# A change to a kernel

A Trainium2 kernel in raw Bass. Each change is traced through the code before it is run; then its result is given, and at the end why.

## The inputs

From the reference program:

~~~python
D_MODEL = 1024
BATCH = 1
SEQ = 512
DEPTH = 1
GLA_HEADS = 4
GLA_DK = 128
GLA_DV = 128
GLA_RANK = 16
GLA_TAU = 16.0
GLA_CHUNK = 64
CONV_CH = D_MODEL // 2
CONV_K = 3
SWA_Q_HEADS = 8
SWA_KV_HEADS = 2
SWA_HEAD_DIM = 64
SWA_WINDOW = 128
D_FF = 2816
FFN_CONV_K = 3
N_BRANCH = 3
EPS = 1e-6
MIX_SIZES = (
    GLA_HEADS * GLA_DK,
    GLA_HEADS * GLA_DK,
    GLA_HEADS * GLA_DV,
    GLA_HEADS * GLA_DV,
    GLA_RANK,
    CONV_CH,
    CONV_CH,
    CONV_CH,
    SWA_Q_HEADS * SWA_HEAD_DIM,
    SWA_KV_HEADS * SWA_HEAD_DIM,
    SWA_KV_HEADS * SWA_HEAD_DIM,
    N_BRANCH * D_MODEL,
)
D_IN_TOTAL = sum(MIX_SIZES)
N_META = 16
D_MIX = 2 * D_MODEL
HG_WIDTH = D_MIX // 2
HG_DK = 128
HG_HEADS = HG_WIDTH // 128
HG_DV = HG_WIDTH // HG_HEADS
HG_KEY = HG_HEADS * HG_DK
HG_CHUNK = 16
M2_WIDTH = D_MIX - HG_WIDTH
M2_HEADDIM = 64
M2_HEADS = M2_WIDTH // M2_HEADDIM
M2_STATE = 128
M2_GROUPS = 2
M2_HPG = M2_HEADS // M2_GROUPS
M2_GN = M2_GROUPS * M2_STATE
M2_CONV = 4
def setup_inputs(seed=0):
    out = dict(first_inputs(seed))
    for name, value in second_inputs(seed + 1).items():
        if name != "x":
            out[name + "_2"] = value
    return out
def setup_inputs(seed=0):
    import zlib
    import numpy as np
    out = dict(_drawn_inputs(seed))
    spreads = {}
    factors = {'gla_b_alpha': 8.0,
     'gla_norm_g': 7.108,
     'swa_sinks': 8.0,
     'g_ffn': 3.373,
     'hg_lb_logits_2': 8.0,
     'hg_norm_w_2': 3.248,
     'm2_conv_b_2': 3.42,
     'm2_d_2': 2.761,
     'ffn_conv_b_2': 4.798}
    for name, (base, spread) in spreads.items():
        noise = np.random.default_rng([zlib.crc32(name.encode()), seed]).standard_normal(out[name].shape)
        drawn = base * np.exp(spread * noise) if base else spread * noise
        out[name] = jnp.asarray(drawn.astype(out[name].dtype))
    for name, factor in factors.items():
        out[name] = (out[name] * factor).astype(out[name].dtype)
    return out
~~~

## The kernel

This version passes the check below. Parts that the changes do not touch are left out, as marked.

~~~python
from contextlib import ExitStack
import numpy as np
import concourse.bass as bass
from concourse import mybir
ALU = mybir.AluOpType
ACT = mybir.ActivationFunctionType
AXX = mybir.AxisListType.X
F32 = mybir.dt.float32
F32R = mybir.dt.float32r
I32 = mybir.dt.int32
P = 128
D = 1024
KD = D // P
SEQ = 512
META = 16
T2 = META + SEQ
BLK = 128
NBLK = SEQ // BLK
BANK = 512
EPS = 1e-6
GLA_H, GLA_C, GLA_RANK, GLA_TAU = 4, 64, 16, 16.0
SWA_G, SWA_T, SWA_HD, SWA_W = 2, 4, 64, 128
CONV_T = 4
FF = 2816
# ... lines 25 to 30 stand in the diff
PER = 8
RAW = 3
# ... lines 33 to 42 stand in the diff
        o[name] = at
        at += n
    full("ga", 0, "w_in", o["ga"])
# ... lines 46 to 63 left out
    hq, hf, hi, hg, mz, mx, mb, mc, dt = 0, 1024, 2048, 3072, 4096, 5120, 6144, 6400, 6656
    for h in range(HG_H):
# ... lines 66 to 68 left out
        full("hg", h, "w_in_2", hg + h * P)
    full("dt", 0, "w_in_2", dt)
    for g in range(M2_G):
# ... lines 72 to 85 stand in the diff
    for m in range(KD):
        full("down2", m, "ffn_w_down_2", m * P, "a", FT)
    return groups, first2
GROUPS, FIRST2 = plan()
NG = len(GROUPS)
# ... lines 91 to 95 left out
GROUP_OF = {(k, i): n for n, (k, i, _) in enumerate(GROUPS)}
# ... lines 97 to 112 left out
def columns(g):
    kind = GROUPS[g][0]
    if g < FIRST2 or kind == "down2":
        return META, T2
    return (USED, T2) if kind in ("oh", "om", "up2") else (0, T2)
# ... lines 118 to 125 left out
PCOL, NPAR = {}, 0
# ... lines 127 to 130 left out
    PCOL[_name] = NPAR
    NPAR += _n
def schedule():
    after = {g: [] for g in range(NG)}
    def put(kind, idx, *what):
        after[GROUP_OF[(kind, idx)]].extend(what)
# ... lines 137 to 143 left out
    for h in range(HG_H):
        at = [(k, h + 1) for k in names] if h + 1 < HG_H else tail
# ... lines 146 to 150 left out
        after[g].sort(key=lambda s: s[0] == "prep")
    put("sq", 3, ("swa_v", 0))
    for n in range(SWA_G * NBLK):
        put("gate", (n, 0), ("swa_a", n))
# ... lines 155 to 177 stand in the diff
        steps.extend(after[g])
    return steps
STEPS = schedule()
NORMS = ["g_mix", "g_ffn", "norm1", "norm2", "final"]
TILE_NO = {}
for _kind, _i in STEPS:
# ... lines 184 to 191 stand in the diff
                "up": [("a", _j[0])] if _k == "up" and _j[1] else [],
                "up2": [("a2", _j[0])] if _k == "up2" and _j[1] else []}.get(_k, [])
    for _t in _new:
# ... lines 195 to 201 left out
def program(nc, weights, xT, metaT, params, consts, cmask, w_alpha, outT):
    with ExitStack() as ctx:
# ... lines 204 to 207 left out
        ps = ctx.enter_context(nc.psum_tensor("ps", [P, 8, BANK], F32))
        pf = ps[:].rearrange("p b n -> p (b n)")
        h_res = sb("h_res", [P, KD, T2])
# ... lines 211 to 217 left out
        ones = sb("ones", [P, P])
# ... lines 219 to 221 left out
        full = sb("full", [P, 2, T2])
        ident = cst[:, 0:128]
        dist = cst[:, 128:384]
        seg16 = cst[:, 416:416 + T2]
        seg128 = cst[:, 416 + T2:416 + 2 * T2]
        below = msk[:, P:2 * P]
        seg64 = cst[:, 416 + 2 * T2:416 + 2 * T2 + SEQ]
        def pc(name, i=0, rows=P):
            return par[0:rows, PCOL[name] + i:PCOL[name] + i + 1]
        def carve(arena):
            at = [0]
            def take(*shape, at_=None):
                n = int(np.prod(shape))
                a = at[0] if at_ is None else at_
                at[0] = max(at[0], a + n)
                v = arena[:, a:a + n]
                if len(shape) == 2:
                    v = v.rearrange("p (a b) -> p a b", b=shape[1])
                if len(shape) == 3:
                    v = v.rearrange("p (a b c) -> p a b c", b=shape[1], c=shape[2])
                return v
# ... lines 243 to 259 left out
        v_hi = sb("v_hi", [P, KD, T2], F32R, s3)
        v_lo = sb("v_lo", [P, KD, T2], F32R, s3)
# ... lines 262 to 264 left out
        take, at = carve(arena1[:, :])
# ... lines 266 to 284 left out
        take, at = carve(arena2[:, :])
# ... lines 286 to 298 left out
        lb, lb1 = take(HG_H), take(HG_H)
        fs1, qs1 = take(T2), take(T2)
# ... lines 301 to 309 stand in the diff
        m_al = take(2, NBLK, at_=10 * T2 + 2 * NBLK * M2_H + 2 * M2_H + 8)
        m_dte = take(2, NBLK, at_=10 * T2 + 2 * NBLK * M2_H + 2 * M2_H + 24)
# ... lines 312 to 314 left out
        m_y = take(M2_T, T2, at_=o2)
# ... lines 316 to 321 left out
        m_x = take(2, T2, at_=o2)
        o2 += 2 * T2
        m_er = take(2, T2, at_=o2)
        o2 += 2 * T2
        m_at = take(2, NBLK, BLK, at_=o2)
        m_atm = take(2, META, at_=o2 + 8 * BLK)
        o2 += 8 * BLK + 2 * META
# ... lines 329 to 335 stand in the diff
        assert max(o2, hg_end) <= N3, (o2, hg_end, N3)
        par_in, meta_in, alpha_in = sem("par_in"), sem("meta_in"), sem("alpha_in")
# ... lines 338 to 347 left out
        tile_lo = sem("tile_lo")
        act_part, silu_ok, f_ok = sem("act_part"), sem("silu_ok"), sem("f_ok")
        negb_ok, lbd_ok, lbe_ok, lb_ok = sem("negb_ok"), sem("lbd_ok"), sem("lbe_ok"), sem("lb_ok")
        pa_ok, sp_ok, cum_ok, exp_ok, ready = (sem(x) for x in ("pa_ok", "sp_ok", "cum_ok", "exp_ok", "ready"))
        sc_turned, sc_ok = sem("scores_turned"), sem("scores_ok")
        st_a, st_b, st_c, st_d = sem("st_a"), sem("st_b"), sem("st_c"), sem("st_d")
        attn_ok, tok_ok, state_ok, o_ok, r_ok = (sem(x) for x in ("attn_ok", "tok_ok", "state_ok", "o_ok", "r_ok"))
        sw_s, sw_m, sw_e, sw_p, sw_t, sw_pt, sw_o = (sem(f"swa_{x}") for x in
                                                     ("scores", "max", "exp", "prob", "turned", "probT", "out"))
# ... lines 357 to 363 stand in the diff
            return pf[0:rows, base_of(g):base_of(g) + c1 - c0]
        def product_done(eng, g):
            eng.wait_ge(unit_end, group_end(g))
        def evacuated(eng, g):
            eng.wait_ge(acc_free[slot_of(g)], TURN[g] + 1)
        def sums(which):
            c0, c1 = norm_columns(which)
            first = 7 * BANK if c1 - c0 <= BANK else 7 * BANK - (c1 - c0) // 2
            return first, c1 - c0
# ... lines 373 to 380 stand in the diff
        def _(sp):
            x_v = xT.rearrange("(k p) t -> p k t", p=P)
            for k in range(0, KD, 2):
                sp.dma_start(h_res[:, k:k + 2, META:T2], x_v[:, k:k + 2, :]).then_inc(x_in[k // 2], 16)
            sp.dma_start(par[:, :], params).then_inc(par_in, 16)
            for s in range(SLABS):
                if s >= RAW:
                    sp.wait_ge(w_lo_ok, s - RAW + 1)
                n = min(PER, len(UNITS) - PER * s) * UNIT
                sp.dma_start(w_raw[:, s % RAW, 0:n], weights[s, :, 0:n]).then_inc(w_in[s % RAW], 16)
                if s == 0:
                    sp.dma_start(cst[:, :], consts).then_inc(par_in, 16)
                    sp.dma_start(msk[:, :], cmask).then_inc(par_in, 16)
                    sp.dma_start(wal[0:GLA_RANK, :], w_alpha).then_inc(alpha_in, 16)
                    sp.dma_start(h_res[:, :, 0:META], metaT.rearrange("(k p) t -> p k t", p=P)).then_inc(meta_in, 16)
            out_v = outT.rearrange("(k p) t -> p k t", p=P)
            for k in range(KD):
                sp.wait_ge(out_ok, k + 1)
                sp.dma_start(out_v[:, k, :], h_res[:, k, META:T2]).then_inc(out_done, 16)
            sp.wait_ge(out_done, 16 * KD)
        @block.gpsimd
        def _(pool):
            def slab(s):
                n = min(PER, len(UNITS) - PER * s) * UNIT
                pool.wait_ge(w_hi_ok, s + 1)
                nc.gpsimd.tensor_tensor(w_lo[:, s % SPL, 0:n], w_raw[:, s % RAW, 0:n], w_hi[:, s % SPL, 0:n],
                                        ALU.subtract).then_inc(w_lo_ok, 1)
            def ssm_gate(t):
                if t % 4 == 0:
                    return
                pool.wait_ge(ssm_sem["sq"], t + 1)
# ... lines 412 to 418 stand in the diff
                    until = min(SLABS, (FIRST_UNIT[i + 1] - 1) // PER + AHEAD + 1)
                    for s in range(done, until):
# ... lines 421 to 425 left out
        def _(pe):
            def mm(out, lhsT, rhs, start=True, stop=True):
                return nc.tensor.matmul(out, lhsT, rhs, start=start, stop=stop)
            def turn(out, x):
                k = x.shape[0]
                return nc.tensor.transpose(out, x, ident[0:k, 0:k])
            def group(g):
                kind, idx, units = GROUPS[g]
                c0, c1 = columns(g)
                if TURN[g]:
                    evacuated(pe, [k for k in range(g) if slot_of(k) == slot_of(g)][-1])
# ... lines 437 to 443 stand in the diff
                    s, w = u // PER, UNIT * (u % PER)
                    if n == 0 or u % PER == 0:
                        pe.wait_ge(w_lo_ok, s + 1)
                    if op == "u":
# ... lines 448 to 450 left out
                        pe.wait_ge(u_lo_ok, KD * NORMS.index(which) + i + 1)
                    elif op[0] == "y":
# ... lines 453 to 455 left out
                        else:
                            pe.wait_ge(tile_lo, TILE_NO[("y", 4 * int(op[1]) + i)])
                    elif op == "m":
                        hi, lo = m_hi[:, i, :], m_lo[:, i, :]
                        pe.wait_ge(tile_lo, TILE_NO[("m", i)])
# ... lines 461 to 474 left out
            def norm(which):
# ... lines 476 to 494 left out
            def head_a(n):
# ... lines 496 to 504 left out
                for b in range(NBLK):
                    at = b * BLK
# ... lines 507 to 538 left out
            def head_c(n):
                gla = n < GLA_H
                vt, at_, st, qz = (g_vtok, g_attn, g_state, g_qZ) if gla else (h_vtok, h_attnT, h_state, qz2)
# ... lines 542 to 565 left out
            def swa_a(n):
# ... lines 567 to 573 left out
                c0 = SWA_W if b == 0 else 0
                for i in range(2):
                    for g in range(SWA_G):
                        lo = slice(SWA_HD * g, SWA_HD * (g + 1))
                        col = (4 + g) * BANK + 256 * i
# ... lines 579 to 581 left out
            def swa_b(n):
# ... lines 583 to 586 left out
                for t in range(SWA_T):
                    for j in range(1 if b == 0 else 0, 2):
                        col = 6 * BANK + 256 * t + BLK * j
                        last = turn(pf[:, col:col + BLK], s_P[:, t, j * BLK:(j + 1) * BLK])
                last.then_inc(sw_t, 1)
            def swa_c(n):
# ... lines 593 to 596 left out
                for i in range(2):
                    js = range(1 if b == 0 else 0, 2)
                    at = (2 * th + i) * BLK
# ... lines 600 to 602 left out
                            last = mm(ps[lo, 3, at:at + BLK], s_vtok[:, b - 1 + j, lo], s_PT[:, 2 * g + i, j, :],
                                      start=(j == js[0]), stop=(j == 1))
                last.then_inc(sw_o, 1)
# ... lines 606 to 630 stand in the diff
                    pe.wait_ge(S["bt"], M2_G)
                    pe.wait_ge(S["cb"], M2_G)
# ... lines 633 to 644 stand in the diff
            def ssm_b(t):
                g = t // 4
                pe.wait_ge(S["xt"], t + 1)
# ... lines 648 to 650 left out
                last.then_inc(S["B"], 1)
            def ssm_c(t):
                pe.wait_ge(S["state"], t + 1)
                pe.wait_ge(S["attn"], t + 1)
# ... lines 655 to 660 left out
                        mm(out[i], m_st[:, b, rows], m_er[:, i, META + b * BLK:META + (b + 1) * BLK], start=False)
                for i, rows in enumerate(side):
                    last = mm(ps[rows, 7, 288:304], m_xtm[0:META, 0, rows], m_atm[0:META, i, :])
# ... lines 664 to 671 stand in the diff
                      "head_c": head_c, "head_d": head_d, "swa_v": lambda _: swa_v(), "swa_a": swa_a,
                      "swa_b": swa_b, "swa_c": swa_c, "ssm_dt": lambda _: ssm_dt(), "ssm_bc": ssm_bc,
# ... lines 674 to 678 left out
        def _(act):
            chain = [0]
            table = [None]
            def f(out, in_, func, **k):
                if func in (ACT.Tanh, ACT.Sigmoid, ACT.Silu):
                    table[0] = func
                return nc.scalar.activation(out, in_, func, **k)
            def exp_ln():
                if table[0] != "exp_ln":
                    nc.scalar.preload_act_table_set("natural_log_exp_and_others")
                    table[0] = "exp_ln"
            def link(ins):
                chain[0] += 1
                ins.then_inc(act_chain, 1)
                act.wait_ge(act_chain, chain[0])
# ... lines 694 to 704 left out
            def group(g):
                split_weights(g)
                kind, i, _ = GROUPS[g]
                free = acc_free[slot_of(g)]
# ... lines 709 to 746 left out
                elif kind == "gate":
# ... lines 748 to 750 left out
                    elif n == 0:
                        act.wait_ge(tile_lo, TILE_NO[("y", 2 * GLA_H - 1)])
                    f(mrg[:, KD + n % 2, :], x, ACT.Tanh, scale=0.5).then_inc(free, 1)
                elif kind in ("up", "up2"):
# ... lines 755 to 757 left out
                    dst = ffn[:, (j % 2) * 2 + half, :]
                    if j >= 2:
                        act.wait_ge(tile_lo, TILE_NO[(a, j - 2)])
                    if kind == "up":
                        f(dst, x, ACT.Identity, scale=pc("fconv", 3 * c + 2)).then_inc(act_part, 1)
                    else:
                        f(dst, x[:, META - USED:], ACT.Identity, scale=pc("fconv2", 3 * c + 2),
                          bias=pc("fconvb2", c)).then_inc(act_part, 1)
                    if half:
# ... lines 767 to 795 stand in the diff
            def square(which_k):
                which, k = which_k
                i = NORMS.index(which)
                residual_ready(act, which, k)
                c0, c1 = norm_columns(which)
# ... lines 801 to 803 left out
                f(full[:, k % 2, 0:n] if k else r_bc[:, 0:n], h_res[:, k, c0:c1], ACT.Square).then_inc(sq_ok, 1)
# ... lines 805 to 813 left out
            def norm(which):
                i = NORMS.index(which)
                c0, c1 = norm_columns(which)
# ... lines 817 to 823 left out
                if which == "norm1":
# ... lines 825 to 830 left out
                    c0, n = 0, T2
# ... lines 832 to 902 left out
            def swa_v(_):
                act.wait_ge(sv_t, 1)
                f(s_vtok, ps[:, 4, :].rearrange("p (b t) -> p b t", t=P), ACT.Copy).then_inc(sv_ok, 1)
            def swa_a(n):
                c0 = SWA_W if n < SWA_G else 0
# ... lines 908 to 910 left out
                else:
                    act.wait_ge(st_c, GLA_H)
# ... lines 913 to 915 left out
                f(s_small[:, 4, :], s_small[:, 2, :], ACT.Exp).then_inc(sw_e, 1)
            def swa_b(n):
# ... lines 918 to 920 left out
                    act.wait_ge(sw_o, n)
                f(s_PT[:, :, j:, :], pf[:, 6 * BANK:8 * BANK].rearrange("p (t j c) -> p t j c", j=2, c=BLK)[:, :, j:, :],
                  ACT.Copy).then_inc(sw_pt, 1)
# ... lines 924 to 931 stand in the diff
                if g == 0:
                    act.wait_ge(tile_lo, TILE_NO[("v", HG_H - 1)])
                f(m_bt[:, g], ps[:, 4, :].rearrange("p (b t) -> p b t", t=P), ACT.Copy)
                act.wait_ge(S["cb"], g + 1)
                f(m_btm[0:META, g, :], ps[0:META, 7, 0:128], ACT.Copy).then_inc(S["bt"], 1)
            def ssm_a(t):
                act.wait_ge(S["A"], t + 1)
                for i in range(2):
# ... lines 940 to 943 left out
                    last = f(m_atm[0:META, i, :], ps[0:META, 7, 16 * i:16 * i + 16], ACT.Relu, scale=-1.0,
                             bias=m_colm[0:META, 0, 2 * t + i:2 * t + i + 1])
# ... lines 946 to 948 left out
                f(m_dtm[0:META, :], m_dtm[0:META, :], ACT.Exp).then_inc(S["exp"], 1)
                for i in range(2):
                    h = 2 * t + i
                    for b in range(NBLK):
                        last = f(m_at[:, i, b, :], ps[:, 4 + i, b * BLK:(b + 1) * BLK], ACT.Relu, scale=-1.0,
                                 bias=m_cols[:, 0, b, h:h + 1])
                link(last)
                f(m_atm[0:META], m_atm[0:META], ACT.Exp, scale=-1.0)
# ... lines 957 to 964 stand in the diff
                r = m_sq[:, g, :]
                f(r[:, META:T2], ps[:, 5, :], ACT.Ln, scale=1.0 / SEQ, bias=pc("eps"))
                link(f(r[:, 0:META], ps[:, 6, 384:400], ACT.Ln, scale=1.0 / SEQ, bias=pc("eps")))
# ... lines 968 to 974 stand in the diff
                    stages[kind](i)
        @block.vector
        def _(dve):
            chain = [0]
            V = nc.vector
            S = ssm_sem
            def link(ins):
                chain[0] += 1
                ins.then_inc(dve_chain, 1)
                dve.wait_ge(dve_chain, chain[0])
            def tt(out, a, b, op):
                return V.tensor_tensor(out, a, b, op)
            def mul(out, a, b):
                return V.tensor_tensor(out, a, b, ALU.mult)
            def half_mul(out, a, b):
                return V.scalar_tensor_tensor(out=out, in0=a, scalar=0.5, in1=b, op0=ALU.mult, op1=ALU.mult)
            def madd(out, a, s, b):
                return V.scalar_tensor_tensor(out=out, in0=a, scalar=s, in1=b, op0=ALU.mult, op1=ALU.add)
            def twice_silu(out, th, x):
                return V.scalar_tensor_tensor(out=out, in0=th, scalar=1.0, in1=x, op0=ALU.add, op1=ALU.mult)
            def parts(hi, lo, x):
                link(V.tensor_copy(hi, x))
                tt(lo, x, hi, ALU.subtract).then_inc(tile_lo, 1)
            def group(g):
                kind, i, _ = GROUPS[g]
                free = acc_free[slot_of(g)]
# ... lines 1001 to 1023 left out
                elif kind == "cb":
                    mul(c_a, x, c_y).then_inc(free, 1)
                    dve.wait_ge(free, TURN[g] + 1)
                    parts(y_hi[:, GLA_H + i, :], y_lo[:, GLA_H + i, :], c_a)
                elif kind == "y":
# ... lines 1029 to 1031 left out
                    twice_silu(more if br else part, gate, x).then_inc(free, 1)
                    if br:
                        dve.wait_ge(free, TURN[g] + 1)
                        last = tt(part, part, more, ALU.add)
                    if br == 2:
                        link(last)
                        parts(m_hi[:, m, :], m_lo[:, m, :], part)
                elif kind == "wo":
# ... lines 1040 to 1046 stand in the diff
                elif kind in ("up", "up2"):
                    j, half = i
                    c = FT * half + j
                    dst = ffn[:, (j % 2) * 2 + half, :]
                    if kind == "up":
                        link(madd(dst[:, 1:], x[:, 0:SEQ - 1], pc("fconv", 3 * c + 1), dst[:, 1:]))
                        madd(dst[:, 2:], x[:, 0:SEQ - 2], pc("fconv", 3 * c), dst[:, 2:]).then_inc(free, 1)
                    else:
                        o = META - USED
                        link(madd(dst, x[:, o - 1:o - 1 + SEQ], pc("fconv2", 3 * c + 1), dst))
                        madd(dst, x[:, o - 2:o - 2 + SEQ], pc("fconv2", 3 * c), dst).then_inc(free, 1)
                    if half:
                        dve.wait_ge(free, TURN[g] + 1)
                        dve.wait_ge(silu_ok, j + 1 + (0 if kind == "up" else FT + M2_T + 2 * M2_G))
                        link(mul(ffn[:, 6, :], ffn[:, 4 + j % 2, :], dst))
# ... lines 1062 to 1085 stand in the diff
                i = NORMS.index(which)
                c0, c1 = norm_columns(which)
                n = c1 - c0
                if (which, k) == ("g_mix", 0):
                    V.memset(ones[:, :], 1.0).then_inc(zeroed, 1)
                if k:
                    dve.wait_ge(sq_ok, KD * i + k + 1)
                    tt(r_bc[:, 0:n], r_bc[:, 0:n], full[:, k % 2, 0:n], ALU.add).then_inc(sq_added, 1)
                if which == "norm1" and k:
                    dve.wait_ge(sq2_ok, k + 1)
                    tt(ffn[:, 0, :], ffn[:, 0, :], ffn[:, 1 + k % 2, :], ALU.add).then_inc(sq2_added, 1)
                if which == "norm1" and k == 0:
                    dve.wait_ge(meta_sq, 1)
                    V.tensor_reduce(ffn[:, 4, 0:META], ffn[:, 3, 0:KD * META].rearrange("p (k t) -> p t k", t=META),
                                    AXX, ALU.add).then_inc(meta_sum, 1)
                    mul(gain1[:, :], par[:, PCOL["g_final"]:PCOL["g_final"] + KD],
                        par[:, PCOL["norm1"]:PCOL["norm1"] + KD])
            def norm(which):
# ... lines 1104 to 1106 left out
                c0, c1 = norm_columns(which)
                n = c1 - c0
                two = which == "norm1"
                if two:
# ... lines 1111 to 1116 left out
                    c0, n = 0, T2
# ... lines 1118 to 1262 left out
            def swa_a(n):
                b, th = n // SWA_G, n % SWA_G
                c0 = SWA_W if b == 0 else 0
# ... lines 1266 to 1281 left out
            def swa_c(n):
# ... lines 1283 to 1288 left out
                tt(y_lo[:, to, b * BLK:(b + 1) * BLK], x, hi, ALU.subtract).then_inc(sw_lo, 1)
            def ssm_dt(_):
                V.memset(m_cb, 0.0)
                link(V.memset(m_cbm, 0.0))
            def ssm_bc(g):
                dve.wait_ge(S["bct"], g + 1)
# ... lines 1295 to 1298 left out
            def ssm_a(t):
# ... lines 1300 to 1302 left out
                dve.wait_ge(S["cols"], 1)
                dve.wait_ge(S["row"], t + 1)
                for i in range(2):
                    tt(m_dtm[rm, i:i + 1], ps[rm, 7, 16 * i + 15:16 * i + 16], m_colm[rm, 0, h0 + i:h0 + i + 1],
                       ALU.subtract)
# ... lines 1308 to 1314 stand in the diff
                mul(m_xt[:, 0].rearrange(split, i=2), xt, bc(m_cols[:, 1, :, h0:h0 + 2], M2_P))
                mul(m_xtm[rm, 0, :].rearrange("p (i d) -> p i d", i=2), xtm, bc(m_colm[rm, 1, h0:h0 + 2], M2_P))
# ... lines 1317 to 1320 left out
                mul(m_xtm[rm, 1, :].rearrange("p (i d) -> p i d", i=2), xtm, bc(m_dtm[rm, :], M2_P))\
                    .then_inc(S["xt"], 1)
                dve.wait_ge(S["decay"], t + 1)
# ... lines 1324 to 1326 left out
                last.then_inc(S["attn"], 1)
            def ssm_b(t):
                dve.wait_ge(S["B"], t + 1)
# ... lines 1330 to 1337 left out
                last.then_inc(S["state"], 1)
            def ssm_c(t):
                dve.wait_ge(S["C"], t + 1)
                madd(m_y[:, t, META:T2], m_x[:, t % 2, META:T2], pc("m2d", t), ps[:, 4, :])
                madd(m_y[:, t, 0:META], m_x[:, t % 2, 0:META], pc("m2d", t), ps[:, 7, 288:304]).then_inc(S["y"], 1)
# ... lines 1343 to 1361 stand in the diff
                    stages[kind](i)
def constants():
# ... lines 1364 to 1375 left out
def lay_out(a):
# ... lines 1377 to 1384 left out
    w = np.zeros((SLABS, P, PER * UNIT), np.float32)
    for u, (name, k, col, _, _) in enumerate(UNITS):
# ... lines 1387 to 1392 stand in the diff
        p[:, PCOL[name]:PCOL[name] + v.shape[1]] = v
    def tiles(v):
# ... lines 1395 to 1405 left out
    put("conv", taps(a["conv_w"][0]))
    put("fconv", taps(a["ffn_conv_w"][0]))
# ... lines 1408 to 1415 stand in the diff
            "params": p, "consts": c, "cmask": mask, "w_alpha": np.ascontiguousarray(a["gla_w_alpha"][0])}
def kernel(**inputs):
# ... lines 1418 to 1427 left out
~~~

## The check

Each version is built for the chip and then run in the instruction-level simulator with its race detector on. The run must end, and the outputs must be finite and agree with the reference within bounds. A version can fail by a data race, a semaphore race, a deadlock, NaN or inf, wrong values, a read of memory that it has not written, or a refusal by the build. The simulator fills memory that was never written with NaN and refuses most reads of bytes that still belong to an earlier tile. The race detector takes semaphore waits and drains, with what follows from them, as order. Queue order serves between TensorE's matmuls and transposes, except in the row-tile case below; on another engine it does not order a compute instruction's write after an earlier compute instruction's read, whatever the distance. It also counts as data races, when nothing orders them, two engines on one PSUM bank and 32-partition quadrant, reads included; two matmuls from different row tiles of one tiling mode into one bank and quadrant; and two Pool instructions in which different Q7 cores both read or both write the same 16 partitions, the cores being counted from each operand's start partition. A wait on an engine's compute instruction covers its earlier compute instructions. Most reads of SBUF or PSUM bytes last written under another tensor's name are refused, padding included.

## Change 1, to the kernel above

~~~diff
--- before.py
+++ after.py
@@ -25,6 +25,7 @@
 FT = FF // P
 HG_H, HG_C, HG_S = 8, 32, 16
 M2_T, M2_H, M2_G, M2_P = 8, 16, 2, 64
+M2_R = 32 + M2_H
 SUB = BLK // HG_C
 USED = META - 4
 UNIT = 128
@@ -33,10 +34,18 @@
 SPL = 3
 AHEAD = SPL - 1
 MERGE = [(m, br) for m in range(KD) for br in range(2)] + [(m, 2) for m in range(KD)]
+SSM_ORDER = [("mx", 0), ("mz", 0), ("oh", 0)]
+for _t in range(M2_T):
+    SSM_ORDER += [("mz", _t)] if _t else []
+    SSM_ORDER += [("mx", _t + 1)] if _t + 1 < M2_T else []
+    SSM_ORDER += {0: [("oh", 1), ("oh", 2)], 1: [("oh", 3), ("oh", 4)], 2: [("oh", 5), ("oh", 6)], 3: [("oh", 7)],
+                  4: [("om", (0, 0)), ("om", (0, 1))], 5: [("om", (0, 2)), ("om", (0, 3))], 6: [("om", (0, 4))],
+                  7: [("om", (0, 5)), ("om", (0, 6)), ("om", (0, 7))]}[_t]
+SSM_ORDER += [("om", (1, m)) for m in range(KD)]
 def plan():
     groups = []
-    def full(kind, n, matrix, col, op="u", k=KD, k0=0):
-        groups.append((kind, n, [(matrix, k0 + i, col, op, i) for i in range(k)]))
+    def full(kind, n, matrix, col, op="u", k=KD, k0=0, i0=0):
+        groups.append((kind, n, [(matrix, k0 + i, col, op, i) for i in range(i0, i0 + k)]))
     o, at = {}, 0
     for name, n in (("gq", 512), ("gk", 512), ("gv", 512), ("gr", 512), ("ga", 16), ("cx", 512), ("cb", 512),
                     ("cc", 512), ("sq", 512), ("sk", 128), ("sv", 128), ("gates", 3072)):
@@ -72,14 +81,12 @@
         full("mb", g, "w_in_2", mb + g * P)
     for g in range(M2_G):
         full("mc", g, "w_in_2", mc + g * P)
-    for t in range(M2_T):
-        full("mx", t, "w_in_2", mx + t * P)
-        full("oh", t, "w_out_2", t * P, "v")
-        if t:
-            full("mz", t - 1, "w_in_2", mz + (t - 1) * P)
-    full("mz", M2_T - 1, "w_in_2", mz + (M2_T - 1) * P)
-    for m in range(KD):
-        full("om", m, "w_out_2", m * P, "v", KD, KD)
+    for kind, t in SSM_ORDER:
+        if kind == "om":
+            full(kind, t, "w_out_2", t[1] * P, "v", 4, KD, 4 * t[0])
+        else:
+            full(kind, t, *{"mx": ("w_in_2", mx + t * P), "mz": ("w_in_2", mz + t * P),
+                            "oh": ("w_out_2", t * P, "v")}[kind])
     for j in range(FT):
         full("up2", (j, 0), "ffn_w_up_2", j * P)
         full("up2", (j, 1), "ffn_w_up_2", FF + j * P)
@@ -155,23 +162,30 @@
         put("gate", (n, 1), ("swa_b", n))
         put("y", (n, 1), ("swa_c", n))
     for kind, which in (("wo", "g_ffn"), ("down", "norm1"), ("om", "norm2"), ("down2", "final")):
+        at = [(1, k) if kind == "om" else k for k in range(KD)]
         for k in range(KD):
-            put(kind, k, ("square", (which, k)))
-        put(kind, KD - 1, ("norm", which))
+            put(kind, at[k], ("square", (which, k)))
+        put(kind, at[-1], ("norm", which))
     put("down", KD - 1, ("bounds", 0))
     put("hf", 0, ("second_start", 0))
     put("hq", 0, ("second_start", 1))
-    put("mx", 0, ("ssm_dt", 0), ("ssm_bc", 0))
-    put("oh", 0, ("ssm_bc", 1))
-    for t in range(M2_T):
-        put("oh", t, ("ssm_a", t))
-    put("mx", 1, ("ssm_b", 0), ("ssm_c", 0))
+    put("mc", 1, ("ssm_dt", 0))
+    put("mx", 0, ("ssm_bc", 0))
+    put("mz", 0, ("ssm_bc", 1), ("ssm_a", 0))
+    put("oh", 0, ("ssm_b", 0))
     for t in range(1, M2_T):
-        put("mz", t - 1, ("ssm_gate", t - 1), ("ssm_b", t))
-        if t == 5:
-            put("mx", t + 1, ("ssm_sum", 0))
-        put(*(("mx", t + 1) if t + 1 < M2_T else ("mz", t)), ("ssm_c", t))
-    put("mz", M2_T - 1, ("ssm_gate", M2_T - 1), ("ssm_norm", 0), ("ssm_sum", 1), ("ssm_norm", 1))
+        last = SSM_ORDER[SSM_ORDER.index(("mz", t)) - 1]
+        put(*last, ("ssm_a", t))
+        put("mz", t, ("ssm_gate", t - 1), ("ssm_b", t))
+        if t == 4:
+            put("mz", t, *(("ssm_v2", k) for k in range(4)))
+        if t > 4:
+            put("mz", t, ("ssm_v2", t - 1))
+        put("mx", t, ("ssm_c", t - 1))
+    put("mx", 5, ("ssm_sum", 0))
+    put("om", (0, 6), ("ssm_c", M2_T - 1))
+    put("om", (0, 7), ("ssm_gate", M2_T - 1), ("ssm_v2", M2_T - 1))
+    put("om", (1, 0), ("ssm_sum", 1))
     steps = [("square", ("g_mix", k)) for k in range(KD)] + [("norm", "g_mix")]
     for g in range(NG):
         steps.append(("group", g))
@@ -184,8 +198,8 @@
     _new = []
     if _kind == "head_d":
         _new = [("y", _i) if _i < GLA_H else ("v", _i - GLA_H)]
-    if _kind == "ssm_norm":
-        _new = [("v2", 4 * _i + t) for t in range(4)]
+    if _kind == "ssm_v2":
+        _new = [("v2", _i)]
     if _kind == "group":
         _k, _j, _ = GROUPS[_i]
         _new = {"cb": [("y", GLA_H + (_j if _k == "cb" else 0))], "y": [("m", _j[0])] if _k == "y" and _j[1] == 2 else [],
@@ -301,9 +315,10 @@
         f2, q2 = (fs, fs1), (qs0, qs1)
         h_attnT = take(NBLK, BLK)
         hg_end = at[0]
-        m_bc = take(4, T2, at_=0)
-        dt_t, ac_t, sp1, sp2 = (take(T2, at_=(4 + i) * T2) for i in range(4))
-        cv = take(2, T2, at_=8 * T2)
+        m_bc = [take(T2, at_=i * T2) for i in (1, 5, 7, 8)]
+        cv = [take(T2, at_=i * T2) for i in (0, 2)]
+        dt_t, ac_t, sp = (take(T2, at_=i * T2) for i in (3, 4, 9))
+        om_r = m_bc[0]
         m_cols = take(2, NBLK, M2_H, at_=10 * T2)
         m_colm = take(2, M2_H, at_=10 * T2 + 2 * NBLK * M2_H)
         m_a = take(1, at_=10 * T2 + 2 * NBLK * M2_H + 2 * M2_H)
@@ -329,7 +344,7 @@
         m_xt = take(2, NBLK, P, at_=o2)
         m_xtm = take(2, P, at_=o2 + 8 * P)
         o2 += 10 * P
-        m_z = take(2, T2, at_=6 * T2)
+        m_z = [take(T2, at_=i * T2) for i in (6, 9)]
         m_sq = take(2, T2, at_=o2)
         o2 += 2 * T2
         m_st = take(NBLK, P, at_=11 * T2)
@@ -357,7 +372,7 @@
         sv_t, sv_ok, sw_hi, sw_lo = sem("sv_turned"), sem("sv_ok"), sem("swa_hi"), sem("swa_lo")
         ssm_sem = {x: sem("ssm_" + x) for x in
                    ("a0", "dt", "cum", "turned", "cols", "bct", "bt", "cb", "x", "A", "row", "diff", "exp", "alast",
-                    "decay", "dte", "xt", "attn", "ce", "B", "state", "C", "y", "gated", "sq", "added", "sum", "r")}
+                    "decay", "dte", "xt", "attn", "ce", "B", "state", "C", "y", "gated", "sq", "added", "sum", "r", "v2hi")}
         block = ctx.enter_context(nc.Block())
         def acc(g, rows=P):
             c0, c1 = columns(g)
@@ -373,8 +388,10 @@
         def residual_ready(eng, which, k):
             if which == "g_mix":
                 eng.wait_ge(x_in[k // 2], 16)
+            elif which == "norm2":
+                evacuated(eng, GROUP_OF[("om", (1, k))])
             else:
-                evacuated(eng, GROUP_OF[({"g_ffn": "wo", "norm1": "down", "norm2": "om", "final": "down2"}[which], k)])
+                evacuated(eng, GROUP_OF[({"g_ffn": "wo", "norm1": "down", "final": "down2"}[which], k)])
         def main(v):
             return v[:, META:T2].rearrange("p (b t) -> p b t", t=BLK)
         @block.sync
@@ -412,7 +429,7 @@
                 if t % 4 > 1:
                     pool.wait_ge(ssm_sem["added"], 3 * (t // 4) + t % 4 - 1)
                 total = m_sq[:, t // 4, :]
-                nc.gpsimd.tensor_tensor(total, total, m_z[:, t % 2, :], ALU.add).then_inc(ssm_sem["added"], 1)
+                nc.gpsimd.tensor_tensor(total, total, m_z[t % 2], ALU.add).then_inc(ssm_sem["added"], 1)
             done = 0
             for kind, i in STEPS:
                 if kind == "group":
@@ -437,7 +454,7 @@
                 elif g >= FIRST2:
                     for k in LAST1:
                         evacuated(pe, k)
-                rows = {"ga": GLA_RANK, "dt": M2_H}.get(kind, P)
+                rows = {"ga": GLA_RANK, "dt": M2_R}.get(kind, P)
                 out = acc(g, rows)
                 for n, (_, _, _, op, i) in enumerate(units):
                     u = FIRST_UNIT[g] + n
@@ -606,25 +623,26 @@
             S = ssm_sem
             def ssm_dt():
                 pe.wait_ge(S["cum"], 1)
-                pe.wait_ge(r_ok, GLA_H + HG_H)
+                pe.wait_ge(state_ok, GLA_H + HG_H)
                 for i, v in enumerate((ac_t, dt_t)):
                     for b in range(NBLK):
-                        turn(ps[:, 7, 64 * i + 16 * b:64 * i + 16 * b + 16],
+                        turn(ps[:, 4, 64 * i + 16 * b:64 * i + 16 * b + 16],
                              v[0:M2_H, META + b * BLK:META + (b + 1) * BLK])
-                    last = turn(ps[0:META, 7, 128 + 16 * i:144 + 16 * i], v[0:M2_H, 0:META])
+                    last = turn(ps[0:META, 4, 128 + 16 * i:144 + 16 * i], v[0:M2_H, 0:META])
                 last.then_inc(S["turned"], 1)
             def ssm_bc(g):
-                pe.wait_ge(S["x"], 2 * M2_G if g else 2 * M2_G)
+                pe.wait_ge(S["x"], 2 * M2_G)
                 pe.wait_ge(S["cols"], 1)
+                pe.wait_ge(r_ok, GLA_H + HG_H)
                 if g:
                     pe.wait_ge(S["bt"], g)
                     pe.wait_ge(S["cb"], g)
                 for b in range(NBLK):
                     cols = slice(META + b * BLK, META + (b + 1) * BLK)
-                    turn(ps[:, 4, b * P:(b + 1) * P], m_bc[:, g, cols])
-                    mm(ps[:, 5, b * P:(b + 1) * P], m_bc[:, g, cols], m_bc[:, 2 + g, cols])
-                turn(ps[0:META, 7, 0:128], m_bc[:, g, 0:META])
-                mm(ps[0:META, 7, 128:144], m_bc[:, g, 0:META], m_bc[:, 2 + g, 0:META]).then_inc(S["bct"], 1)
+                    turn(ps[:, 4, b * P:(b + 1) * P], m_bc[g][:, cols])
+                    mm(ps[:, 5, b * P:(b + 1) * P], m_bc[g][:, cols], m_bc[2 + g][:, cols])
+                turn(ps[0:META, 7, 0:128], m_bc[g][:, 0:META])
+                mm(ps[0:META, 7, 128:144], m_bc[g][:, 0:META], m_bc[2 + g][:, 0:META]).then_inc(S["bct"], 1)
             def ssm_a(t):
                 pe.wait_ge(S["x"], 2 * M2_G + t + 1)
                 if t == 0:
@@ -633,12 +651,14 @@
                 else:
                     pe.wait_ge(S["y"], t)
                     pe.wait_ge(S["state"], t)
-                if t == 6:
+                if t == 5:
                     pe.wait_ge(S["r"], 1)
                 for i in range(2):
-                    pick = ident[0:M2_H, 2 * t + i:2 * t + i + 1].broadcast_to((M2_H, P))
-                    mm(ps[:, 4 + i, :], pick, ac_t[0:M2_H, META:T2])
-                    mm(ps[0:META, 7, 16 * i:16 * i + 16], pick[:, 0:META], ac_t[0:M2_H, 0:META])
+                    rows, h = slice(32 * i, 32 * i + M2_H), 32 * i + 2 * t + i
+                    mm(ps[:, 4 + i, :], ident[rows, h:h + 1].broadcast_to((M2_H, P)), ac_t[rows, META:T2])
+                for i in range(2):
+                    pick = ident[0:M2_H, 2 * t + i:2 * t + i + 1].broadcast_to((M2_H, META))
+                    mm(ps[0:META, 7, 16 * i:16 * i + 16], pick, ac_t[0:M2_H, 0:META])
                 for b in range(NBLK):
                     turn(ps[:, 6, b * P:(b + 1) * P], m_x[:, t % 2, META + b * BLK:META + (b + 1) * BLK])
                 turn(ps[0:META, 7, 32:160], m_x[:, t % 2, 0:META]).then_inc(S["A"], 1)
@@ -664,8 +684,8 @@
                 last.then_inc(S["C"], 1)
             def ssm_sum(g):
                 pe.wait_ge(S["added"], 3 * (g + 1))
-                pe.wait_ge(S["attn"], 6 if g == 0 else M2_T)
-                pe.wait_ge(S["state"], 6 if g == 0 else M2_T)
+                pe.wait_ge(S["attn"], 5 if g == 0 else M2_T)
+                pe.wait_ge(S["state"], 5 if g == 0 else M2_T)
                 mm(ps[:, 5, :], ones[:, :], m_sq[:, g, META:T2])
                 mm(ps[:, 6, 384:400], ones[:, :], m_sq[:, g, 0:META]).then_inc(S["sum"], 1)
             stages = {"norm": norm, "group": group, "prep": prep, "head_a": head_a, "head_b": head_b,
@@ -767,29 +787,32 @@
                         evacuated(act, g - 1)
                         f(ffn[:, 4 + j % 2, :], ffn[:, (j % 2) * 2, :], ACT.Silu).then_inc(silu_ok, 1)
                 elif kind == "dt":
-                    act.wait_ge(ready, GLA_H + HG_H)
-                    b = pc("dt_bias", rows=M2_H)
+                    b = pc("dt_bias", rows=M2_R)
                     exp_ln()
-                    y = x[0:M2_H, :]
-                    f(m_a[0:M2_H, :], pc("a_log", rows=M2_H), ACT.Exp)
-                    link(f(sp1[0:M2_H, :], y, ACT.Abs, bias=b))
-                    f(dt_t[0:M2_H, :], y, ACT.Relu, bias=b).then_inc(free, 1)
-                    link(f(sp1[0:M2_H, :], sp1[0:M2_H, :], ACT.Exp, scale=-1.0))
-                    f(sp1[0:M2_H, :], sp1[0:M2_H, :], ACT.Ln, bias=ones[0:M2_H, 0:1]).then_inc(ssm_sem["dt"], 1)
+                    y = x[0:M2_R, :]
+                    f(m_a[0:M2_R, :], pc("a_log", rows=M2_R), ACT.Exp)
+                    link(f(sp[0:M2_R, :], y, ACT.Abs, bias=b))
+                    f(dt_t[0:M2_R, :], y, ACT.Relu, bias=b).then_inc(free, 1)
+                    link(f(sp[0:M2_R, :], sp[0:M2_R, :], ACT.Exp, scale=-1.0))
+                    f(sp[0:M2_R, :], sp[0:M2_R, :], ACT.Ln, bias=ones[0:M2_R, 0:1]).then_inc(ssm_sem["dt"], 1)
                 elif kind in ("mb", "mc", "mx"):
                     c = m2_channel(kind, i)
                     n = conv_no[0]
                     conv_no[0] += 1
                     if n:
                         act.wait_ge(ssm_sem["x"], n)
-                    f(cv[:, 0, :], x, ACT.Identity, scale=pc("m2conv", 4 * c + 3), bias=pc("m2convb", c))\
+                    else:
+                        act.wait_ge(ready, GLA_H + HG_H - 1)
+                    f(cv[0], x, ACT.Identity, scale=pc("m2conv", 4 * c + 3), bias=pc("m2convb", c))\
                         .then_inc(act_part, 1)
                     evacuated(act, g)
-                    f(cv[:, 1, :], cv[:, 0, :], ACT.Tanh, scale=0.5).then_inc(silu_ok, 1)
+                    f(cv[1], cv[0], ACT.Tanh, scale=0.5).then_inc(silu_ok, 1)
                 elif kind == "mz":
+                    if i == 0:
+                        act.wait_ge(ready, GLA_H + HG_H)
                     if i >= 2:
                         act.wait_ge(ssm_sem["added"], 3 * ((i - 2) // 4) + (i - 2) % 4)
-                    f(m_z[:, i % 2, :], x, ACT.Tanh, scale=0.5).then_inc(act_part, 1)
+                    f(m_z[i % 2], x, ACT.Tanh, scale=0.5).then_inc(act_part, 1)
             def root(out, x, n):
                 link(f(out, x, ACT.Ln, scale=1.0 / n, bias=pc("eps")))
                 return f(out, out, ACT.Exp, scale=-0.5)
@@ -924,8 +947,8 @@
             S = ssm_sem
             def ssm_dt(_):
                 act.wait_ge(S["turned"], 1)
-                f(m_cols, ps[:, 7, 0:128].rearrange("p (a b h) -> p a b h", a=2, b=NBLK), ACT.Copy)
-                f(m_colm[0:META], ps[0:META, 7, 128:160].rearrange("p (a h) -> p a h", a=2), ACT.Copy)\
+                f(m_cols, ps[:, 4, 0:128].rearrange("p (a b h) -> p a b h", a=2, b=NBLK), ACT.Copy)
+                f(m_colm[0:META], ps[0:META, 4, 128:160].rearrange("p (a h) -> p a h", a=2), ACT.Copy)\
                     .then_inc(S["cols"], 1)
             def ssm_bc(g):
                 act.wait_ge(S["bct"], g + 1)
@@ -957,8 +980,14 @@
                 f(m_at, m_at, ACT.Exp, scale=-1.0).then_inc(S["decay"], 1)
             def ssm_gate(t):
                 act.wait_ge(S["gated"], t + 1)
-                out = m_z[:, t % 2, :] if t % 4 else m_sq[:, t // 4, :]
+                out = m_z[t % 2] if t % 4 else m_sq[:, t // 4, :]
                 f(out, m_y[:, t, :], ACT.Square).then_inc(S["sq"], 1)
+                if t == M2_T - 1:
+                    exp_ln()
+            def ssm_v2(t):
+                product_done(act, GROUP_OF[("oh", KD - 1)])
+                act.wait_ge(S["gated"], t + 1)
+                f(v_hi[:, t, :], m_y[:, t, :], ACT.Identity, scale=pc("m2norm", t)).then_inc(S["v2hi"], 1)
             def ssm_sum(g):
                 exp_ln()
                 act.wait_ge(S["sum"], g + 1)
@@ -968,7 +997,7 @@
                 f(r, r, ACT.Exp, scale=-0.5).then_inc(S["r"], 1)
             stages = {"square": square, "norm": norm, "bounds": bounds, "group": group, "prep": prep, "head_a": head_a, "head_b": head_b, "head_c": head_c,
                       "head_d": head_d, "swa_v": swa_v, "swa_a": swa_a, "swa_b": swa_b, "ssm_dt": ssm_dt,
-                      "ssm_bc": ssm_bc, "ssm_a": ssm_a, "ssm_gate": ssm_gate, "ssm_sum": ssm_sum}
+                      "ssm_bc": ssm_bc, "ssm_a": ssm_a, "ssm_gate": ssm_gate, "ssm_v2": ssm_v2, "ssm_sum": ssm_sum}
             for kind, i in STEPS:
                 if kind in stages:
                     nc.scalar.drain()
@@ -1040,7 +1069,14 @@
                     c0, c1 = columns(g)
                     tile = h_res[:, i, c0:c1]
                     madd(tile, x, 0.5, tile).then_inc(free, 1)
-                elif kind in ("down", "oh", "om", "down2"):
+                elif kind == "om":
+                    g2, m = i
+                    c0, c1 = columns(g)
+                    dve.wait_ge(S["r"], g2 + 1)
+                    link(mul(om_r[:, c0:c1], x, m_sq[:, g2, c0:c1]))
+                    tile = h_res[:, m, c0:c1]
+                    tt(tile, tile, om_r[:, c0:c1], ALU.add).then_inc(free, 1)
+                elif kind in ("down", "oh", "down2"):
                     c0, c1 = columns(g)
                     tile = h_res[:, i, c0:c1]
                     tt(tile, x, tile, ALU.add).then_inc(free, 1)
@@ -1062,24 +1098,24 @@
                         parts(a_hi[:, j, :], a_lo[:, j, :], ffn[:, 6, :])
                 elif kind == "dt":
                     dve.wait_ge(S["dt"], 1)
-                    r = slice(0, M2_H)
+                    r = slice(0, M2_R)
                     V.tensor_scalar(m_a[r, :], m_a[r, :], -1.0, None, ALU.mult)
-                    link(tt(dt_t[r, :], dt_t[r, :], sp1[r, :], ALU.add))
-                    link(V.tensor_scalar(sp2[r, :], dt_t[r, :], m_a[r, 0:1], None, ALU.mult))
-                    V.tensor_tensor_scan(ac_t[r, :], seg128[r, :], sp2[r, :], 0.0, ALU.mult, ALU.add)\
+                    link(tt(dt_t[r, :], dt_t[r, :], sp[r, :], ALU.add))
+                    link(V.tensor_scalar(sp[r, :], dt_t[r, :], m_a[r, 0:1], None, ALU.mult))
+                    V.tensor_tensor_scan(ac_t[r, :], seg128[r, :], sp[r, :], 0.0, ALU.mult, ALU.add)\
                         .then_inc(S["cum"], 1)
                 elif kind in ("mb", "mc", "mx"):
                     c = m2_channel(kind, i)
-                    dst = cv[:, 0, :]
+                    dst = cv[0]
                     link(madd(dst[:, 1:], x[:, 0:T2 - 1], pc("m2conv", 4 * c + 2), dst[:, 1:]))
                     link(madd(dst[:, 2:], x[:, 0:T2 - 2], pc("m2conv", 4 * c + 1), dst[:, 2:]))
                     madd(dst[:, 3:], x[:, 0:T2 - 3], pc("m2conv", 4 * c), dst[:, 3:]).then_inc(free, 1)
                     dve.wait_ge(silu_ok, FT + {"mb": 0, "mc": M2_G, "mx": 2 * M2_G}[kind] + i + 1)
-                    out = {"mb": m_bc[:, i % 2, :], "mc": m_bc[:, 2 + i % 2, :], "mx": m_x[:, i % 2, :]}[kind]
-                    link(twice_silu(out, cv[:, 1, :], dst))
+                    out = {"mb": m_bc[i % 2], "mc": m_bc[2 + i % 2], "mx": m_x[:, i % 2, :]}[kind]
+                    link(twice_silu(out, cv[1], dst))
                     V.tensor_scalar(out, out, 0.5, None, ALU.mult).then_inc(S["x"], 1)
                 elif kind == "mz":
-                    z = m_z[:, i % 2, :]
+                    z = m_z[i % 2]
                     twice_silu(z, z, x).then_inc(free, 1)
             def square(which_k):
                 which, k = which_k
@@ -1308,7 +1344,7 @@
                 tt(m_dte, m_al, m_cols[:, 0, :, h0:h0 + 2].rearrange("p b i -> p i b"), ALU.subtract)\
                     .then_inc(S["diff"], 1)
                 for i in range(2):
-                    mul(m_er[:, i, META:T2], m_er[:, i, META:T2], m_bc[:, 2 + g, META:T2])
+                    mul(m_er[:, i, META:T2], m_er[:, i, META:T2], m_bc[2 + g][:, META:T2])
                 xt = ps[:, 6, :].rearrange("p (b i d) -> p b i d", b=NBLK, i=2)
                 xtm = ps[rm, 7, 32:160].rearrange("p (i d) -> p i d", i=2)
                 split = "p b (i d) -> p b i d"
@@ -1343,19 +1379,15 @@
             def ssm_gate(t):
                 evacuated(dve, GROUP_OF[("mz", t)])
                 dve.wait_ge(S["y"], t + 1)
-                half_mul(m_y[:, t, :], m_y[:, t, :], m_z[:, t % 2, :]).then_inc(S["gated"], 1)
-            def ssm_norm(g):
-                dve.wait_ge(S["r"], g + 1)
-                product_done(dve, GROUP_OF[("oh", KD - 1)])
-                for t in range(4 * g, 4 * g + 4):
-                    y = m_y[:, t, :]
-                    link(V.scalar_tensor_tensor(out=y, in0=y, scalar=pc("m2norm", t), in1=m_sq[:, g, :],
-                                                op0=ALU.mult, op1=ALU.mult))
-                    parts(v_hi[:, t, :], v_lo[:, t, :], y)
+                half_mul(m_y[:, t, :], m_y[:, t, :], m_z[t % 2]).then_inc(S["gated"], 1)
+            def ssm_v2(t):
+                dve.wait_ge(S["v2hi"], t + 1)
+                V.scalar_tensor_tensor(out=v_lo[:, t, :], in0=m_y[:, t, :], scalar=pc("m2norm", t), in1=v_hi[:, t, :],
+                                       op0=ALU.mult, op1=ALU.subtract).then_inc(tile_lo, 1)
             stages = {"square": square, "norm": norm, "bounds": bounds, "second_start": second_start, "group": group, "prep": prep, "head_a": head_a, "head_b": head_b,
                       "head_d": head_d, "swa_a": swa_a, "swa_c": swa_c, "ssm_dt": ssm_dt,
                       "ssm_bc": ssm_bc, "ssm_a": ssm_a, "ssm_b": ssm_b, "ssm_c": ssm_c, "ssm_gate": ssm_gate,
-                      "ssm_norm": ssm_norm}
+                      "ssm_v2": ssm_v2}
             for kind, i in STEPS:
                 if kind in stages:
                     V.drain()
@@ -1387,6 +1419,8 @@
         m = a[name][0][rows_of(name, k), cols_of(col)]
         if name == "w_in" and col == 2048:
             m = m[:, 0:GLA_RANK]
+        if name == "w_in_2" and col == 6656:
+            m = np.concatenate([m, np.zeros((P, 32 - M2_H), np.float32), m], 1)
         w[u // PER, :, UNIT * (u % PER):UNIT * (u % PER) + m.shape[1]] = m
     p = np.zeros((P, NPAR), np.float32)
     def put(name, v):
@@ -1408,8 +1442,9 @@
     put("m2conv", taps(a["m2_conv_w_2"][0]))
     put("fconv2", taps(a["ffn_conv_w_2"][0]))
     put("sinks", np.broadcast_to(a["swa_sinks"][0][None, :], (P, 8)))
-    p[0:M2_H, PCOL["dt_bias"]] = a["m2_dt_bias_2"][0]
-    p[0:M2_H, PCOL["a_log"]] = a["m2_a_log_2"][0]
+    for r in (0, 32):
+        p[r:r + M2_H, PCOL["dt_bias"]] = a["m2_dt_bias_2"][0]
+        p[r:r + M2_H, PCOL["a_log"]] = a["m2_a_log_2"][0]
     p[:, PCOL["eps"]] = EPS
     c, mask = constants()
     return {"weights": w, "xT": np.ascontiguousarray(a["x"][0].T), "metaT": np.ascontiguousarray(a["meta_tokens_2"].T),
~~~

### Trace

1. The hunks in order.
 - Constants: `M2_R = 48`; `SSM_ORDER`; `full` gains `i0`; `om` becomes 2x8 groups of 4 units.
 - `schedule`: the ssm steps move and `ssm_v2` replaces `ssm_norm`. `TILE_NO` follows.
 - Arena: `m_bc`, `cv`, `sp`, `m_z` take new T2 slots; `om_r = m_bc[0]`. Semaphore `v2hi` is new.
 - `residual_ready` and the Pool operand follow the new names.
 - PE: `dt` has 48 rows; `ssm_dt` uses bank 4; `ssm_bc` and `ssm_a` change, the latter with row tiles at 0 and 32; `ssm_sum` waits for 5.
 - ACT: the `ready` wait leaves `dt` and goes to the first conv (11) and to `mz` 0 (12); `ssm_v2` is added.
 - DVE: `om` scales by `r`; `dt` reuses `sp`; `ssm_v2` is added.
 - Host: `dt` weights, bias and `a_log` are duplicated at row 32.

2. Order by hand. `SSM_ORDER` is mx0, mz0, oh0, mx1, oh1, oh2, mz1, mx2, oh3, oh4, mz2, mx3, oh5, oh6, mz3, mx4, oh7, mz4, mx5, om00, om01, mz5, mx6, om02, om03, mz6, mx7, om04, mz7, om05, om06, om07, om10..om17. `ssm_a(1)` sits on oh2, after `ssm_c(0)` on mx1. `ssm_a(4)` sits on oh7 and `ssm_a(5)` on om01. For every t, a(t), b(t), c(t) keep that order, and a(t) follows c(t-1), so `pe.wait_ge(S["y"], t)` and `pe.wait_ge(S["state"], t)` are met by earlier steps.

3. `m_x` has two slots. mx2 rewrites slot 0 after DVE's `ssm_c(0)`, and mx3 rewrites slot 1 after `ssm_c(1)` on mx2. PE's reads in `ssm_a` precede DVE's later ssm waits. Closed.

4. Sum 0. It stands on mx5 after `ssm_c(4)`. `attn >= 5` and `state >= 5` come from a(4) and b(4); `added >= 3` comes from gates 1 to 3, gate 3 being on mz4. It writes banks 5 and 6. `ssm_a(5)` writes them next, and `if t == 5: pe.wait_ge(S["r"], 1)` holds it back. om00 follows mx5, so DVE's `S["r"] >= 1` is reachable.

5. Can om10 deadlock? DVE waits for `r >= 2`, while sum 1 stands after om10. PE finishes the om10 matmuls, needing v2 tiles up to 7 (DVE made tile 7 on om07) and an earlier slot release, then runs sum 1. `added >= 6` needs gate 7, also on om07. ACT waits on nothing from DVE's om10 before its own sum 1. om11 onward is evacuated after `r`. No cycle.

6. `om_r` is one buffer for consecutive groups: `link(mul(om_r...))`, then `tt(tile, tile, om_r...)`, then om01 writes `om_r` again. Queue order would not cover that write after read, and no `free` wait separates them. The DVE loop has `if kind in stages: V.drain()` and `"group"` is in that dictionary, so a drain precedes each group. That closes it. The first tenant of slot 1, B of group 0, is read by PE in `ssm_bc(0)`, far ahead of om00 and behind DVE's `wait_ge(S["bct"], g + 1)`.

7. Arena slots: m_bc 1, 5, 7, 8; cv 0, 2; dt_t 3; ac_t 4; sp 9; m_z 6, 9. Only slot 9 is shared. mz1's Tanh writes it after ACT's `ssm_dt` waited for `turned`, which follows `cum`, which follows the scan reading `sp`. Ordered. In `dt`, `sp` is rewritten after a linked `tt` that read it.

8. `m_z` reuse. For i=2 the added count is 0, but ACT's gate 0 on mz1 waited for `gated >= 1`, so DVE's read is done. For i=3 `added >= 1` covers Pool's read of slot 1. For i=6 the value is 3, and gate 4 on mz5 covers DVE. Closed.

9. v2. ACT's `ssm_v2(0..3)` on mz4 waits `product_done(... ("oh", KD - 1))`, and oh7 stands before mz4. So `v_hi` is rewritten after PE read both halves, and DVE's `v_lo` write inherits this through `v2hi >= t + 1`. The calls run 0..7 in order, so the counts fit, and one `tile_lo` increment per call matches `_new`. `m_y` is no longer overwritten after gating, so ACT's Square and Identity are safe.

10. Arithmetic. `om` (1,m) has `range(4, 8)`, weight rows KD+4..KD+7 and v tiles 4..7. The factor r is equal across partitions because `ones` sums them, so scaling after the matmul matches scaling before. Columns 12..528 are used for `x`, `m_sq` and `om_r` alike.

11. Row tiles in `ssm_a`: rows 0..15 write bank 4 and rows 32..47 write bank 5. The PSUM page of the Trainium skill puts the hazard on different row tiles in one bank and quadrant; here the banks differ. The bank 7 pair both start at row 0. `h = 32 + 2t + 1` hits the identity diagonal. Rows 16..31 have zero weights and zero parameters: dt is ln 2, a finite value that no `ssm_a` pick reads. `ac_t` rows 32..47 are written under that name by the 48-row scan.

12. The 48 output rows: the host concatenates 16 + 16 + 16 columns, within a unit. `x[0:M2_R]` reads what the 48-row matmul wrote. A 48-column stationary at partition 0 is legal.

13. Bank 4 in `ssm_dt`: ACT's copy precedes `cols`, and `ssm_bc` waits `cols >= 1` before rewriting bank 4. Before it, `state_ok >= 12` replaces `r_ok`. Whether another reader of bank 4 from the last head remains depends on head lines left out.

14. The `dt` group now writes slots 3, 4, 9 and `m_a` without `ready >= 12`, and DVE's `ssm_dt` memsets move up to mc1. The owners of those bytes during the last head stand in omitted carve lines, as do the tail steps. The other waits are graded (11 for cv, 12 for slot 6, `r_ok` for `ssm_bc`), but those lines cannot be checked here.

15. Sum 1 against norm2: `residual_ready` waits on om (1,k), which implies `r >= 2`, so ACT has read banks 5 and 6 before its squares, and the norm follows `sq_ok`. `up2` still counts `FT + M2_T + 2 * M2_G` silus, with the mb, mc, mx order unchanged.

16. Weighing: no printed line gives a certain fault. The riskiest printed access is the back-to-back reuse of `om_r`, closed by `V.drain()` before each group. The remaining risk is a race between the early `dt` or `ssm_dt` writes and the last head. The forecast is a pass.

Verdict before the run: it passes the check (chance of passing: 66 in 100).

### Result

The version deadlocked.

~~~text
DeadlockException: Deadlock detected!
simulate(): machine quiescent with 20 timeline(s) still parked — deadlock:
  core 0 I-1080: parked on SemWait { wait: SyncWait { sync_type: semaphore, id: 110, ant_name: Some("w_hi_ok"), wait_mode: sem_ge_imm, wait_value: Some(214), wait_reg: None }, receive_overhead_ns: 35 }
  core 0 I-11179: parked on SemWait { wait: SyncWait { sync_type: semaphore, id: 117, ant_name: Some("acc_free4"), wait_mode: sem_ge_imm, wait_value: Some(35), wait_reg: None }, receive_overhead_ns: 12 }
  core 0 I-16932: parked on SemWait { wait: SyncWait { sync_type: semaphore, id: 117, ant_name: Some("acc_free4"), wait_mode: sem_ge_imm, wait_value: Some(35), wait_reg: None }, receive_overhead_ns: 8 }
[cut]
~~~

## Trying a fix

Two timelines wait for `acc_free4` >= 35; these are likely ACT and PE. A third, `w_hi_ok` >= 214, matches Pool's `slab(213)`. The message is cut. In `schedule`, the norm loop puts `("square", ("norm2", 0))` on om (1,0) before the later `put("om", (1, 0), ("ssm_sum", 1))`. ACT therefore runs the square first, whose `residual_ready` awaits DVE's release of om (1,0). DVE's `om` branch first awaits `S["r"]` >= 2, which only ACT's `ssm_sum(1)` raises, behind that square. ACT then splits no more weights, and PE cannot refill the slot. The new `S["r"]` wait together with that `put` set it off. A repair must issue sum 1 before the square. Queuing it first on the same group keeps PE's order. Sum 0 on mx 5 already precedes om (0,0).

~~~diff
--- before.py
+++ after.py
@@ -162,4 +162,5 @@
         put("gate", (n, 1), ("swa_b", n))
         put("y", (n, 1), ("swa_c", n))
+    put("om", (1, 0), ("ssm_sum", 1))
     for kind, which in (("wo", "g_ffn"), ("down", "norm1"), ("om", "norm2"), ("down2", "final")):
         at = [(1, k) if kind == "om" else k for k in range(KD)]
@@ -186,5 +187,4 @@
     put("om", (0, 6), ("ssm_c", M2_T - 1))
     put("om", (0, 7), ("ssm_gate", M2_T - 1), ("ssm_v2", M2_T - 1))
-    put("om", (1, 0), ("ssm_sum", 1))
     steps = [("square", ("g_mix", k)) for k in range(KD)] + [("norm", "g_mix")]
     for g in range(NG):
~~~

ACT now reaches `ssm_sum(1)` right after its part of om (1,0). Its input needs gate 7 and PE's sum, neither of which needs om (1,0) released. `S["r"]` reaches 2, DVE releases the group, and the square proceeds. No count or tile number changes, and `exp_ln` still precedes the logarithm. What remains is a race hidden by the early stop, in the left-out norm lines. A pass is more likely than not. Chance of passing: 74 in 100.

The patched version passed the check.

The run confirms that issuing `("ssm_sum", 1)` ahead of the first `norm2` square ends the deadlock, and it brought out no race of the kind that the forecast left open; the patched version was not run on a chip. The patch cures the fault. It adds no wait and gives up no part of the change: PE, which has no square stage, still runs sum 1 right after om (1,0). The readings of `acc_free4` are marked as likely.

## Why change 1 failed

The deciding rule comes from the code: waits on one engine stand in program order, so a wait that needs an increment issued later on the same engine, directly or through another engine, never ends. Before the change `("ssm_sum", 1)` stood on the last `mz` group, ahead of every `om` group, and DVE's `om` release did not wait for `S["r"]`. A chip would hang too, as an unsatisfiable set of semaphore waits, which the Trainium skill's page "Debugging Trainium Hangs" lists as a usual cause (not run).

The trace in hindsight. Step 5 went wrong: "ACT waits on nothing from DVE's om10 before its own sum 1." It placed sum 1 after om10 without listing what else the `om` (1,0) entry held, so its "No cycle" is false.

Step 15 went wrong as well. It held both halves, that `residual_ready` waits on om (1,k) and that this "implies `r >= 2`", and concluded that ACT had already read banks 5 and 6. ACT's own `ssm_sum(1)` produces that `r`, so in the failing version the implication was the cycle.

Step 16's "no printed line gives a certain fault" falls with them. Its doubts about the last head were not borne out by the patched version, which passed.

To carry over. When a change makes an evacuation wait on a value that another engine computes in a later step, write out the full step list at that point, appended entries included, and check that the computing engine does not first meet a wait that needs that same evacuation, directly or through another engine.
